# A change to a kernel

A Trainium2 kernel in raw Bass. Each change is traced through the code before it is run; then its result is given, and at the end why.

## The inputs

From the reference program:

~~~python
D_MODEL = 1024
BATCH = 1
SEQ = 256
DEPTH = 2
GRID_W = 64
CTX_LEN = 256
D_MIX = D_MODEL
HEAD_DIM = 64
ATT_W = D_MIX // 2
N_HEADS = ATT_W // HEAD_DIM
N_KV_HEADS = 2
GQA_GROUP = N_HEADS // N_KV_HEADS
KV_W = N_KV_HEADS * HEAD_DIM
CONV_W = D_MIX // 4
FOUR_W = D_MIX - ATT_W - CONV_W
FOUR_HEADS = 4
FOUR_HEAD_DIM = FOUR_W // FOUR_HEADS
CONV_K = 31
WINDOW = 128
BLOCK = 128
ROPE_BASE = 10000.0
EPS = 1e-6
NEG_INF = -1e30
SPLITS = (ATT_W, KV_W, KV_W, ATT_W, CONV_W, CONV_W, CONV_W, FOUR_W, FOUR_W)
IN_W = ATT_W + 2 * KV_W + ATT_W + 3 * CONV_W + 2 * FOUR_W
DEPTH_2 = 1
ROPE_THETA = 10000.0
RMS_EPS = 1e-6
Q_BLOCK = 128
A_HEADS = 8
A_KV_HEADS = 2
IDX_HEADS = 4
IDX_DIM = 64
TOPK_MAX = 256
B_PATTERNS = ((128, 1), (512, 4), (2048, 16))
B_N_GROUPS = 3
B_HEADS = 8
MEM_LEN = 256
M_HEADS = 4
M_HEAD_DIM = 128
BRANCH_WIDTH = 512
N_BRANCHES = 3
MOE_GROUPS = 4
EXPERTS_PER_GROUP = 4
N_EXPERTS = 16
MOE_TOPK = 2
EXPERT_HIDDEN = 512
IN_WIDTH = 6212
def setup_inputs(seed=0):
    out = dict(first_inputs(seed))
    for name, value in second_inputs(seed + 1).items():
        if name != "x":
            out[name + "_2"] = value
    return out
def setup_inputs(seed=0):
    import zlib
    import numpy as np
    out = dict(_drawn_inputs(seed))
    spreads = {}
    factors = {'attn_sink': 8.0,
     'conv_b': 3.333,
     'conv_ln_g': 4.75,
     'conv_ln_b': 3.989,
     'b_four': 4.503,
     'g_mem_2': 8.0,
     'b_gate_2': 2.725,
     'b_group_2': 29.84,
     'b_sub_2': 43.792,
     'g_final_2': 7.774,
     'g_ffn_2': 6.942}
    for name, (base, spread) in spreads.items():
        noise = np.random.default_rng([zlib.crc32(name.encode()), seed]).standard_normal(out[name].shape)
        drawn = base * np.exp(spread * noise) if base else spread * noise
        out[name] = jnp.asarray(drawn.astype(out[name].dtype))
    for name, factor in factors.items():
        out[name] = (out[name] * factor).astype(out[name].dtype)
    return out
~~~

## The kernel

This version passes the check below. Parts that the changes do not touch are left out, as marked.

~~~python
from contextlib import ExitStack
import numpy as np
import concourse.bass as bass
from concourse import mybir
ALU = mybir.AluOpType
ACT = mybir.ActivationFunctionType
AX = mybir.AxisListType
F32 = mybir.dt.float32
P = 128
D = 1024
KT = D // P
SEQ = 256
TT = SEQ // P
DEPTH = 2
HEADS, KVH, HD = 8, 2, 64
CONV_W, CONV_K = 256, 31
PAD = CONV_K // 2
N_EXP, EPG, TOPK = 16, 4, 64
NEG = -1e30
GONE = -3e38
EPS = 1e-6
CB, CA, KK, VV, QQ, FU, GA, GC, GF = 0, 2, 4, 5, 6, 10, 12, 16, 18
IN1 = 20
AQ, AK, AV, IQ, IK, BQ, BK, BV, MQ = 0, 4, 5, 6, 8, 9, 21, 33, 45
IN2 = 49
MK, MV = IN2, IN2 + 4
AT = {AQ + i: i for i in range(5)} | {IQ + i: 5 + i for i in range(3)} | {BQ + i: 8 + i for i in range(24)} \
    | {MQ + i: 32 + i for i in range(4)} | {MK + i: 36 + i for i in range(4)}
ADA = 24
N_HEAD_BLOCKS = DEPTH * (ADA + IN1 + KT) + IN2 + 8 + ADA + 12 + KT
PADDED = N_HEAD_BLOCKS + N_HEAD_BLOCKS % 2
UNIT = 2
SLOTS = 6
EXP_UNITS = 6
N_UNITS = PADDED // UNIT + N_EXP * EXP_UNITS
COL = {}
# ... lines 37 to 44 left out
N_COL = _n
# ... lines 46 to 65 left out
def constants():
# ... lines 67 to 74 left out
    def rope(c, table, half, pos_of):
# ... lines 76 to 81 left out
        for m in range(P):
            if m % (2 * half) < half:
                rot[m + half, m] = -1.0
            else:
                rot[m - half, m] = 1.0
        c[:, slice(*table["rot"])] = rot
# ... lines 88 to 108 left out
def build(nc, w_stream, x_in, mem_in, cols_in, wfour_in, wsmall_in, c0_in, c1_in, c2_in, out):
    ctx = ExitStack()
    with ctx:
        def sb(name, shape):
            return ctx.enter_context(nc.sbuf_tensor(name, shape, F32))
        def sem(name):
            return ctx.enter_context(nc.semaphore(name))
        ring = sb("ring", [P, SLOTS, UNIT, KT * P])
        X = sb("X", [P, 2, KT, SEQ])
        H = sb("H", [P, 2, KT, SEQ])
        PR = sb("PR", [P, 2 * IN1, SEQ])
        UN = sb("UN", [P, 4352])
        Y = sb("Y", [P, 16, SEQ])
        RS = sb("RS", [P, 512])
        RI = sb("RI", [P, 512])
        MOD = sb("MOD", [P, DEPTH, ADA, 2])
        GS = sb("GS", [P, KT, 2])
        SC = sb("SC", [P, KT, 2])
        cols = sb("cols", [P, N_COL])
        SK = sb("SK", [P, DEPTH * HEADS])
        ST = sb("ST", [P, 4, 4])
        O = sb("O", [P, 4, 512])
        S = sb("S", [P, 2, 772])
        PT = sb("PT", [P, 2, 768])
        SQ = sb("SQ", [P, 2, 512])
        RT = sb("RT", [P, 2, SEQ])
# ... lines 135 to 138 left out
        IW = sb("IW", [P, TT, 8])
        M8 = sb("M8", [P, TT, 8])
        RO = sb("RO", [P, TT, 96])
        CM = sb("CM", [P, TT, N_EXP])
        P1 = PR.rearrange("p (t s) n -> p t s n", s=2)
        YB = Y.rearrange("p (t s) n -> p t s n", s=2)
        U = UN[:, 0:1144].rearrange("p (t s n) -> p t s n", t=2, s=2)
        CV = UN[:, 1144:2168].rearrange("p (t s n) -> p t s n", t=2, s=2)
        FT = UN[:, 2168:3192].rearrange("p (t n) -> p t n", t=4)
        VT = UN[:, 3192:3704].rearrange("p (t n) -> p t n", t=4)
        H1 = H.rearrange("p s k n -> p (s k n)")
        CS = H1[:, 0:2048].rearrange("p (f s n) -> p f s n", f=2, s=2)
        FF = H1[:, 2048:3072].rearrange("p (f s n) -> p f s n", f=2, s=2)
        BVT = UN[:, 0:3072].rearrange("p (t n) -> p t n", t=TT)
        AVT = UN[:, 3072:3328].rearrange("p (t n) -> p t n", t=TT)
        MVT = UN[:, 3328:4352].rearrange("p (t n) -> p t n", t=TT)
        X1 = X[:, 1, :, :].rearrange("p k n -> p (k n)")
        DS = X1[:, 0:512].rearrange("p (t n) -> p t n", t=TT)
        MA = X1[:, 512:1024].rearrange("p (t n) -> p t n", t=TT)
        RL = X1[:, 1024:2048].rearrange("p (h n) -> p h n", h=4)
        E1 = PR.rearrange("p t n -> p (t n)")
        SG = E1[:, 0:512].rearrange("p (b n) -> p b n", b=2)
        HI = E1[:, 512:1536].rearrange("p (k n) -> p k n", k=4)
        CW = E1[:, 1536:1792]
        DG = E1[:, 1792:2048].rearrange("p (t n) -> p t n", t=TT)
        lin = [ctx.enter_context(nc.psum_tensor(f"lin{i}", [P, 512], F32)) for i in range(2)]
        aux = [ctx.enter_context(nc.psum_tensor(f"aux{i}", [P, 512], F32)) for i in range(2)]
        sc = ctx.enter_context(nc.psum_tensor("sc", [P, 2, 1024], F32))
        unit_in = [sem(f"unit_in{i}") for i in range(SLOTS)]
        unit_free = sem("unit_free")
        cols_in_s, x_in_s, consts_in, mem_in_s, c2_in_s, out_s = (
            sem(n) for n in ("cols_in", "x_in", "consts_in", "mem_in", "c2_in", "out_stored"))
        lin_ready, lin_taken = sem("lin_ready"), sem("lin_taken")
        aux_ready, aux_taken = sem("aux_ready"), sem("aux_taken")
        scores_ready, scores_taken = sem("scores_ready"), sem("scores_taken")
        bias_ready, probs_ready, sink_in, attn_out = (sem(n) for n in ("bias_ready", "probs_ready", "sink_in", "attn_out"))
        silu_c, sinks_ready, pads_ready = sem("silu_c"), sem("sinks_ready"), sem("pads_ready")
        sq_ready, sq_used = sem("sq_ready"), sem("sq_used")
        dve_step = sem("dve_step")
        roped, conv_done, conv_sq, conv_norm, conv_act = (
            sem(n) for n in ("roped", "conv_done", "conv_sq", "conv_norm", "conv_act"))
        idx_mask, merged, gains_ready = sem("idx_mask"), sem("merged"), sem("gains_ready")
        NORMS = ["l0", "l1", "fin1", "mix", "mem", "ffn", "fin2"]
        normed = {n: sem(f"normed_{n}") for n in NORMS}
        shifted = {n: sem(f"shifted_{n}") for n in ("l0", "l1")}
        route_a, route_b = sem("route_logits"), sem("route_exp")
        e_diag, e_cwp, e_cw, e_a, e_b, e_sg, e_hid, e_out, e_acc, e_pe = (
            sem(n) for n in ("e_diag", "e_cw_sum", "e_cw", "e_first", "e_second", "e_silu", "e_hidden",
                             "e_out", "e_added", "e_hidden_used"))
        def col(name, i=0, n=1):
            a = COL[name][0] + i
            return cols[:, a:a + n]
        def t0(name):
            return c0[:, slice(*C0[name])]
        def t1(name):
            return cb[:, slice(*C1[name])]
        def t2(name):
            return cb[:, slice(*C2[name])]
        def item(q, ks, mask, vs, o, scale, sink=None):
            return dict(q=q, ks=ks, mask=mask, vs=vs, o=o, scale=scale, sink=sink, w=sum(k.shape[-1] for k in ks))
        def layer_items(layer):
            found = []
            for s in range(2 if layer == 0 else 1):
                for h in range(HEADS):
                    g = h // (HEADS // KVH)
                    rows = slice(g * HD, g * HD + HD)
                    for t in range(TT):
                        q = P1[rows, QQ + h % 4, s, t * P:(t + 1) * P]
                        if s == 0:
                            ks, mask, js = [P1[rows, KK, :, :].rearrange("p s n -> p (s n)")], t1(f"band{t}"), range(4)
                        else:
                            ks, mask, js = [P1[rows, KK, 1, :]], t1("band0")[:, 256:512], (2, 3)
                        found.append(item(q, ks, mask, [VT[:, j, g * HD:g * HD + HD] for j in js],
                                          O[:, 2 * s + t, h * HD:h * HD + HD], HD ** -0.5, layer * HEADS + h))
            return found
        def branch_a():
            return [item(PR[g * HD:g * HD + HD, AT[AQ] + h % 4, t * P:(t + 1) * P],
                         [PR[g * HD:g * HD + HD, AT[AK], 0:P * (t + 1)]], MA[:, t, 0:P * (t + 1)],
                         [AVT[:, j, g * HD:g * HD + HD] for j in range(t + 1)],
                         O[:, t, h * HD:h * HD + HD], HD ** -0.5)
                    for h in range(HEADS) for g in [h // 4] for t in range(TT)]
        def branch_b():
            return [item(PR[0:HD, AT[BQ], 0:P], [PR[r, AT[BK] + 4 * g + h // 2, 0:P * (t + 1)] for g in range(3)],
                         t2(f"dil{t}"),
                         [BVT[:, j, (4 * g + h // 2) * P + r.start:(4 * g + h // 2) * P + r.start + HD]
                          for g in range(3) for j in range(t + 1)],
                         O[:, 2 + t, h * HD:h * HD + HD], HD ** -0.5)
                    | dict(qs=[PR[r, AT[BQ] + 4 * g + h // 2, t * P:(t + 1) * P] for g in range(3)])
                    for h in range(HEADS) for r in [slice(h % 2 * HD, h % 2 * HD + HD)] for t in range(TT)]
        def branch_m():
            return [item(PR[:, AT[MQ] + h, t * P:(t + 1) * P], [PR[:, AT[MK] + h, :]], t2("zero"),
                         [MVT[:, j, h * P:(h + 1) * P] for j in range(TT)], O[:, t, h * P:(h + 1) * P], P ** -0.5)
                    for h in range(4) for t in range(TT)]
        STAGES = {"l0": layer_items(0), "l1": layer_items(1), "a": branch_a(), "b": branch_b(), "m": branch_m()}
        first, scored_first, n, extra = {}, {}, 0, 0
        for name, items in STAGES.items():
            if name == "a":
                extra = TT
            first[name], scored_first[name] = n, n + extra
            n += len(items)
        IDX_TURN = first["a"]
        turn = {}
        T_LAST = {}
        V_TURN = {}
        block = ctx.enter_context(nc.Block())
        @block.tensor
        def _(pe):
            mm, tr = nc.tensor.matmul, nc.tensor.transpose
            at = {"lin": 0, "aux": 0, "block": 0, "step": 0, "sq": 0}
            def lin_bank(key=None):
                n = at["lin"]
                if n >= 2:
                    pe.wait_ge(lin_taken, n - 1)
                at["lin"] += 1
                if key is not None:
                    turn[key] = n
                return lin[n % 2]
            def aux_bank(key=None):
                n = at["aux"]
                if n >= 2:
                    pe.wait_ge(aux_taken, n - 1)
                at["aux"] += 1
                if key is not None:
                    turn[key] = n
                return aux[n % 2]
            def block_of_weights():
                b = at["block"]
                at["block"] += 1
                u = b // UNIT
                if b % UNIT == 0:
                    pe.wait_ge(unit_in[u % SLOTS], 16 * (u // SLOTS + 1))
                return ring[:, u % SLOTS, b % UNIT, :].rearrange("p (k m) -> p k m", m=P), b % UNIT == 0 and b > 0
            def product(dst, rhs, wait_k=None):
                w, frees = block_of_weights()
                for k in range(KT):
                    if wait_k:
                        wait_k(k)
                    m = mm(dst, w[:, k, :], rhs(k), start=k == 0, stop=k == KT - 1)
                    if k == 0 and frees:
                        m.then_inc(unit_free, 1)
                return m
            def mean_square(name, ns):
                bank = lin_bank(name)
                for k in range(KT):
                    pe.wait_ge(sq_ready, at["sq"] * KT + k + 1)
                    m = mm(bank[:, 0:ns * SEQ], t0("ones_d"), SQ[:, k % 2, 0:ns * SEQ], start=k == 0, stop=k == KT - 1)
                    m.then_inc(lin_ready if k == KT - 1 else sq_used, 1)
                at["sq"] += 1
            def modulation(layer):
                bank = lin_bank(("ada", layer))
                for t in range(ADA):
                    m = product(bank[:, 2 * t:2 * t + 2], lambda k: SC[:, k, :])
                m.then_inc(lin_ready, 1)
            def rotate(key, src, n_done):
                pe.wait_ge(lin_taken, n_done + 1)
                mm(aux_bank(("rot", key))[:, 0:SEQ], cb[:, 0:P], src, start=True, stop=True).then_inc(aux_ready, 1)
            def turn_tile(key, n_done, v, n):
                pe.wait_ge(lin_taken, n_done + 1)
                bank = aux_bank(("turn", key))
                for j in range(n):
                    m = tr(bank[:, j * P:(j + 1) * P], SQ[:, v % 2, j * P:(j + 1) * P], t0("ident"))
                m.then_inc(aux_ready, 1)
            def attention(name):
                items = STAGES[name]
                for i in range(len(items) + 2):
                    if i < len(items):
                        it, s = items[i], scored_first[name] + i
                        if s >= 2:
                            pe.wait_ge(scores_taken, s - 1)
                        a = 0
                        for j, k in enumerate(it["ks"]):
                            q = it["qs"][j] if "qs" in it else it["q"]
                            m = mm(sc[:, s % 2, a:a + k.shape[-1]], q, k, start=True, stop=True, skip_group_check=True)
                            a += k.shape[-1]
                        m.then_inc(scores_ready, 1)
                    if 1 <= i <= len(items):
                        it, g = items[i - 1], first[name] + i - 1
                        pe.wait_ge(probs_ready, g + 1)
                        nk = it["w"] // P
                        for j in range(nk):
                            if j % 4 == 0:
                                bank = lin_bank()
                            m = tr(bank[:, j % 4 * P:(j % 4 + 1) * P], S[:, g % 2, 1 + j * P:1 + (j + 1) * P], t0("ident"))
                            if j % 4 == 3 or j == nk - 1:
                                m.then_inc(lin_ready, 1)
                        T_LAST[g] = at["lin"] - 1
                    if i >= 2:
                        it, g = items[i - 2], first[name] + i - 2
                        pe.wait_ge(lin_taken, T_LAST[g] + 1)
                        V_TURN[g] = at["aux"]
                        bank = aux_bank()
                        nk = len(it["vs"])
                        for j, v in enumerate(it["vs"]):
                            m = mm(bank[:, 0:v.shape[-1]], PT[:, g % 2, j * P:(j + 1) * P], v, start=j == 0, stop=j == nk - 1)
                        m.then_inc(aux_ready, 1)
            def outputs_turned(name, key, base, ns):
                pe.wait_ge(attn_out, first[name] + len(STAGES[name]))
                for j in range(4):
                    bank = aux_bank((key, j))
                    for t in range(ns * TT):
                        m = tr(bank[:, t * P:(t + 1) * P], O[:, base + t, j * P:(j + 1) * P], t0("ident"))
                    m.then_inc(aux_ready, 1)
            pe.wait_ge(silu_c, 1)
            modulation(0)
            pe.wait_ge(consts_in, 4 * 16)
            for layer in range(DEPTH):
                L = f"l{layer}"
                ns = 2 if layer == 0 else 1
                mean_square(L, 2)
                later, v = None, 0
                for t in range(IN1):
                    both = layer == 0 or t in (KK, VV)
                    n = 512 if both else 256
                    bank = lin_bank((L, t))
                    product(bank[:, 0:n], (lambda k: H[:, 0:2, k, :]) if both else (lambda k: H[:, 0, k, :]),
                            (lambda k: pe.wait_ge(shifted[L], 2 * k + 2)) if t == 0 else None).then_inc(lin_ready, 1)
                    if later:
                        later()
                        later = None
                    if t == KK or QQ <= t < FU:
                        later = lambda t=t: rotate((L, t), P1[:, t, 0, :], turn[L, t])
                    elif t == VV or FU <= t < GA:
                        later = lambda t=t, v=v: turn_tile((L, t), turn[L, t], v, 4 if t == VV else ns * TT)
                        v += 1
                n = ns * SEQ
# ... lines 364 to 380 left out
                for f in range(2):
                    pe.wait_ge(aux_taken, turn[L, "dft", ns - 1, f] + 1)
                    bank = aux_bank((L, "mix", f))
                    mm(bank[:, 0:n], t1("bc"), CS[:, f, 0:ns, 0:256], start=True, stop=False)
                    mm(bank[:, 0:n], t1("bs"), CS[:, f, 0:ns, 256:512], start=False, stop=True).then_inc(aux_ready, 1)
                pe.wait_ge(aux_taken, turn[L, "mix", 1] + 1)
                for t in range(2):
# ... lines 388 to 405 left out
            for t in range(IN2):
                bank = lin_bank(("in2", t))
                product(bank[:, 0:SEQ], lambda k: H[:, 0, k, :],
                        (lambda k: pe.wait_ge(normed["mix"], k + 1)) if t == 0 else None).then_inc(lin_ready, 1)
                if later:
                    later()
# ... lines 412 to 436 left out
            for t in range(MK, MK + 8):
                bank = lin_bank(("in2", t))
                product(bank[:, 0:SEQ], lambda k: H[:, 1, k, :],
                        (lambda k: pe.wait_ge(normed["mem"], k + 1)) if t == MK else None).then_inc(lin_ready, 1)
                if later:
                    later()
# ... lines 443 to 462 left out
                    pe.wait_ge(aux_taken, turn["om", 3] + 1)
                for b in range(3):
                    w, frees = block_of_weights()
                    for i in range(2):
                        bank = aux_bank(("branch", 2 * mp + i, b))
                        for k in range(4):
                            m = mm(bank[:, 0:SEQ], w[:, 4 * i + k, :], Y[:, 4 * b + k, :], start=k == 0, stop=k == 3)
                            if frees and i == 0 and k == 0:
                                m.then_inc(unit_free, 1)
                        m.then_inc(aux_ready, 1)
            for t in range(KT):
                bank = aux_bank(("out2", t))
                product(bank[:, 0:SEQ], lambda k: H[:, 1, k, :],
                        (lambda k: pe.wait_ge(merged, k + 1)) if t == 0 else None).then_inc(aux_ready, 1)
            mean_square("ffn", 1)
            bank = aux_bank("route")
            for tt in range(TT):
                for k in range(KT):
                    pe.wait_ge(normed["ffn"], k + 1)
                    m = mm(bank[:, 20 * tt:20 * tt + 20], H[:, 0, k, tt * P:(tt + 1) * P], wsmall[:, k, 0:20],
                           start=k == 0, stop=k == KT - 1)
            m.then_inc(aux_ready, 1)
            pe.wait_ge(aux_taken, at["aux"])
            pe.wait_ge(lin_taken, at["lin"])
            base = PADDED // UNIT
            with pe.Fori(0, N_EXP) as e:
                def unit(j):
                    u = base + j
                    pe.wait_ge(unit_in[u % SLOTS], 16 * (u // SLOTS + 1) + 16 * e)
                    return ring[:, u % SLOTS, :, :]
                pe.wait_ge(e_diag, e + 1)
                for tt in range(TT):
                    m = mm(sc[:, 0, tt * P:(tt + 1) * P], t0("tri")[:, P:2 * P], DG[:, tt, :], start=True, stop=True,
                           skip_group_check=True)
                m.then_inc(e_cwp, 1)
                for t in range(4):
                    w = unit(t).rearrange("p b (k m) -> p b k m", m=P)
                    if t >= 2:
                        pe.wait_ge(e_sg, 4 * e + t - 1)
                    else:
                        pe.wait_ge(e_sg, 4 * e + t - 1 if False else 4 * e)
                    for k in range(KT):
                        m = mm(lin[t % 2][:, 0:SEQ], w[:, 0, k, :], H[:, 0, k, :], start=k == 0, stop=k == KT - 1)
                        if k == 0:
                            m.then_inc(unit_free, 1)
                    m.then_inc(e_a, 1)
                    pe.wait_ge(e_hid, 4 * e + max(t - 1, 0))
                    for k in range(KT):
                        m = mm(aux[t % 2][:, 0:SEQ], w[:, 1, k, :], H[:, 0, k, :], start=k == 0, stop=k == KT - 1)
                    m.then_inc(e_b, 1)
                pe.wait_ge(e_hid, 4 * e + 4)
                pe.wait_ge(e_acc, 4 * e)
                pe.wait_ge(e_cw, e + 1)
                for j in range(2):
                    w = unit(4 + j).rearrange("p b (i k m) -> p b i k m", m=P, i=2)
                    for b in range(2):
                        mp = 2 * j + b
                        for i in range(2):
                            for k in range(4):
                                m = mm(sc[:, mp // 2, mp % 2 * 512 + i * SEQ:mp % 2 * 512 + (i + 1) * SEQ], w[:, b, i, k, :],
                                       HI[:, k, :], start=k == 0, stop=k == 3, skip_group_check=True)
                                if b == 0 and i == 0 and k == 0:
                                    m.then_inc(unit_free, 1)
                        m.then_inc(e_out, 1)
            at["sq"] = at["sq"]
            bank = lin[0]
            turn["fin2"] = at["lin"]
            at["lin"] += 1
            for k in range(KT):
                pe.wait_ge(sq_ready, at["sq"] * KT + k + 1)
                m = mm(bank[:, 0:SEQ], t0("ones_d"), SQ[:, k % 2, 0:SEQ], start=k == 0, stop=k == KT - 1)
                m.then_inc(lin_ready if k == KT - 1 else sq_used, 1)
        @block.sync
        def _(sp):
            def load(u, slot):
                src = w_stream[u] if isinstance(u, int) else w_stream[bass.ds(u, 1)].rearrange("u p b n -> (u p) b n")
                sp.dma_start(ring[:, slot, :, :], src).then_inc(unit_in[slot], 16)
            rounds = N_UNITS // SLOTS
            for slot in range(SLOTS):
                load(slot, slot)
            with sp.Fori(1, rounds) as r:
                for slot in range(SLOTS):
                    sp.wait_ge(unit_free, SLOTS * r + slot - SLOTS + 1)
                    load(SLOTS * r + slot, slot)
            for u in range(rounds * SLOTS, N_UNITS):
                sp.wait_ge(unit_free, u - SLOTS + 1)
                load(u, u % SLOTS)
            sp.wait_ge(normed["fin2"], KT)
            sp.dma_start(out, H[:, 0, :, :]).then_inc(out_s, 16)
            sp.wait_ge(out_s, 16)
        @block.scalar
        def _(act):
            fn = nc.scalar.activation
            at = {"lin": 0, "sq": 0}
            def take():
                n = at["lin"]
                at["lin"] += 1
                act.wait_ge(lin_ready, n + 1)
                return lin[n % 2]
            def squares(name, src, ns, ready):
                for k in range(KT):
                    ready(k)
                    if k >= 2:
                        act.wait_ge(sq_used, (KT - 1) * at["sq"] + k - 1)
                    fn(SQ[:, k % 2, 0:ns * SEQ], src(k), ACT.Square).then_inc(sq_ready, 1)
                at["sq"] += 1
                if name == "mem":
                    act.wait_ge(normed["mix"], 1)
                fn(RS[:, 0:ns * SEQ], take()[:, 0:ns * SEQ], ACT.Sqrt, bias=col("eps")).then_inc(lin_taken, 1)
            def attention(name):
                items = STAGES[name]
                sinks = sum(x["sink"] is not None for n_, its in STAGES.items() for x in its if first[n_] < first[name])
                for i in range(len(items) + 1):
                    if i < len(items):
                        it, g = items[i], first[name] + i
                        act.wait_ge(bias_ready, g + 1)
                        lo = 1
                        if it["sink"] is not None:
                            sinks += 1
                            act.wait_ge(sink_in, sinks)
                            lo = 0
                        p = S[:, g % 2, lo:1 + it["w"]]
                        fn(p, p, ACT.Exp, bias=ST[:, g % 4, 1:2], scale=it["scale"],
                           accum_out=ST[:, g % 4, 2:3]).then_inc(probs_ready, 1)
                    if i >= 1:
                        it, g = items[i - 1], first[name] + i - 1
                        if g >= 2:
                            act.wait_ge(aux_ready, V_TURN[g - 2] + 1)
                        for a in range(0, it["w"], 512):
                            b = min(a + 512, it["w"])
                            fn(PT[:, g % 2, a:b], take()[:, 0:b - a], ACT.Copy).then_inc(lin_taken, 1)
            act.dma_start(cols[:, :], cols_in).then_inc(cols_in_s, 16)
# ... lines 595 to 602 left out
            for layer in range(DEPTH):
                L = f"l{layer}"
                ns = 2 if layer == 0 else 1
                last = (lambda k: None) if layer == 0 else (lambda k: act.wait_ge(aux_taken, turn["l0", "out", k] + 1))
                if layer == 0:
                    act.wait_ge(x_in_s, 16)
# ... lines 609 to 614 left out
                for t in range(IN1):
                    n = 2 if layer == 0 or t in (KK, VV) else 1
                    bank = take()[:, 0:n * SEQ]
                    if t == VV or FU <= t < GA:
                        if v >= 2:
                            act.wait_ge(aux_ready, turn["turn", (L, FU + v - 3 if v > 2 else VV)] + 1)
                        fn(SQ[:, v % 2, 0:n * SEQ], bank, ACT.Copy).then_inc(lin_taken, 1)
                        v += 1
                    else:
                        f = ACT.Sigmoid if t < CA else ACT.Silu if t >= GA else ACT.Copy
                        fn(P1[:, t, 0:n, :], bank, f).then_inc(lin_taken, 1)
                n = ns * SEQ
# ... lines 627 to 636 left out
            act.dma_start(X[:, 1, :, :], mem_in).then_inc(mem_in_s, 16)
            squares("mix", lambda k: X[:, 0, k, :], 1, lambda k: act.wait_ge(normed["fin1"], k + 1))
            squares("mem", lambda k: X[:, 1, k, :], 1, lambda k: act.wait_ge(mem_in_s, 16))
            v = 0
            turned = [AV] + list(range(BV, MQ)) + list(range(MV, MV + 4))
            for t in range(MV + 4):
                bank = take()[:, 0:SEQ]
                if t in turned:
                    if v >= 2:
                        act.wait_ge(aux_ready, turn["turn", ("in2", turned[v - 2])] + 1)
                    fn(SQ[:, v % 2, 0:SEQ], bank, ACT.Copy).then_inc(lin_taken, 1)
                    v += 1
                else:
                    fn(PR[:, AT[t], :], bank, ACT.Copy).then_inc(lin_taken, 1)
            for name in "abm":
                attention(name)
            for t in range(KT):
                for b in range(3):
                    fn(PR[:, 3 * t + b, :], take()[:, 0:SEQ], ACT.Sigmoid, bias=col("b_gate", b * KT + t)).then_inc(lin_taken, 1)
            squares("ffn", lambda k: X[:, 0, k, :], 1, lambda k: act.wait_ge(aux_taken, turn["out2", k] + 1))
            act.wait_ge(route_a, 1)
            for tt in range(TT):
                r = RO[:, tt, :]
                fn(r[:, 44:48], r[:, 0:4], ACT.Exp, bias=r[:, 24:25], accum_out=r[:, 25:26])
                fn(r[:, 26:27], r[:, 27:28], ACT.Exp, bias=r[:, 28:29]).then_inc(route_b, 1)
            with act.Fori(0, N_EXP) as e:
                for t in range(4):
                    act.wait_ge(e_a, 4 * e + t + 1)
                    act.wait_ge(e_hid, 4 * e + max(t - 1, 0))
                    fn(SG[:, t % 2, :], lin[t % 2][:, 0:SEQ], ACT.Silu).then_inc(e_sg, 1)
            act.wait_ge(e_acc, 4 * N_EXP)
            for k in range(KT):
                if k >= 2:
                    act.wait_ge(sq_used, (KT - 1) * at["sq"] + k - 1)
                fn(SQ[:, k % 2, 0:SEQ], X[:, 0, k, :], ACT.Square).then_inc(sq_ready, 1)
            act.wait_ge(lin_ready, at["lin"] + 1)
            fn(RS[:, 0:SEQ], lin[0][:, 0:SEQ], ACT.Sqrt, bias=col("eps")).then_inc(lin_taken, 1)
        @block.gpsimd
        def _(pool):
            nc.gpsimd.memset(U[:, :, :, 0:PAD], 0.0)
            nc.gpsimd.memset(U[:, :, :, PAD + SEQ:], 0.0).then_inc(pads_ready, 1)
            pool.wait_ge(sinks_ready, 1)
            n = 0
            for name in ("l0", "l1"):
                for i, it in enumerate(STAGES[name]):
                    g = first[name] + i
                    if g >= 2:
                        pool.wait_ge(probs_ready, g - 1)
                    nc.gpsimd.tensor_copy(S[:, g % 2, 0:1], SK[:, it["sink"]:it["sink"] + 1]).then_inc(sink_in, 1)
        @block.vector
        def _(dve):
            v = nc.vector
            at = {"aux": 0, "step": 0}
            def step(ins):
                at["step"] += 1
                ins.then_inc(dve_step, 1)
                return at["step"]
            def after(n):
                dve.wait_ge(dve_step, n)
            def take(key=None):
                n = at["aux"]
                assert key is None or turn[key] == n, (key, turn[key], n)
                at["aux"] += 1
                dve.wait_ge(aux_ready, n + 1)
                return aux[n % 2]
            def norm(name, src, dst, gain, ns):
                n = ns * SEQ
                dve.wait_ge(lin_taken, turn[name] + 1)
                after(step(v.reciprocal(RI[:, 0:n], RS[:, 0:n])))
                for k in range(KT):
                    for s in range(ns):
                        v.scalar_tensor_tensor(out=dst(k, s), in0=src(k, s), scalar=gain(k, s), in1=RI[:, s * SEQ:(s + 1) * SEQ],
                                               op0=ALU.mult, op1=ALU.mult).then_inc(normed[name], 1)
                dve.wait_ge(normed[name], ns * KT)
            def modulation(layer):
                dve.wait_ge(lin_taken, turn["ada", layer] + 1)
                for s in range(2):
                    n = step(v.tensor_tensor(MOD[:, layer, :, s], MOD[:, layer, :, s], col(f"b_ada{layer}", 0, ADA), ALU.add))
                return n
            def gains(layer, n):
                after(n)
                for s in range(2):
                    n = step(v.scalar_tensor_tensor(out=GS[:, :, s], in0=MOD[:, layer, KT:2 * KT, s], scalar=1.0,
                                                    in1=col(f"norm_g{layer}", 0, KT), op0=ALU.add, op1=ALU.mult))
                after(n)
            ropes = [0]
            def rope(key, x, cos, sin):
                b = ropes[0] % 2
                ropes[0] += 1
                bank = take(("rot", key))
                v.tensor_tensor(RT[:, b, :], bank[:, 0:SEQ], sin, ALU.mult).then_inc(aux_taken, 1)
                n = step(v.tensor_tensor(x, x, cos, ALU.mult))
                after(n)
                v.tensor_tensor(x, x, RT[:, b, :], ALU.add).then_inc(roped, 1)
            def attention(name):
                items = STAGES[name]
                for i in range(len(items) + 2):
                    if i < len(items):
                        it, s, g = items[i], scored_first[name] + i, first[name] + i
                        if g >= 2:
                            dve.wait_ge(lin_ready, T_LAST[g - 2] + 1)
                        dve.wait_ge(scores_ready, s + 1)
                        w, st = it["w"], ST[:, g % 4, :]
                        most = SK[:, it["sink"]:it["sink"] + 1] if it["sink"] is not None else -3e38
                        v.tensor_tensor_reduce(out=S[:, g % 2, 1:1 + w], in0=sc[:, s % 2, 0:w], in1=it["mask"], scale=1.0,
                                               scalar=most, op0=ALU.add, op1=ALU.max, accum_out=st[:, 0:1]).then_inc(scores_taken, 1)
                        dve.wait_ge(scores_taken, s + 1)
                        v.tensor_scalar(st[:, 1:2], st[:, 0:1], -it["scale"], None, ALU.mult).then_inc(bias_ready, 1)
                    if i >= 2:
                        it, g = items[i - 2], first[name] + i - 2
                        st = ST[:, g % 4, :]
                        dve.wait_ge(probs_ready, g + 1)
                        after(step(v.reciprocal(st[:, 3:4], st[:, 2:3])))
                        bank = take()
                        v.tensor_scalar(it["o"], bank[:, 0:it["o"].shape[-1]], st[:, 3:4], None, ALU.mult).then_inc(attn_out, 1)
                        dve.wait_ge(attn_out, g + 1)
                        v.sem_inc(aux_taken, 1)
            dve.wait_ge(cols_in_s, 16)
            v.tensor_scalar(SK[:, :], col("sink", 0, 16), float(HD) ** 0.5, None, ALU.mult).then_inc(sinks_ready, 1)
            n_mod = modulation(0)
            for layer in range(DEPTH):
                L = f"l{layer}"
                ns = 2 if layer == 0 else 1
                n = ns * SEQ
                gains(layer, n_mod)
                if layer == 0:
                    dve.wait_ge(x_in_s, 16)
                norm(L, lambda k, s: X[:, s, k, :], lambda k, s: H[:, s, k, :], lambda k, s: GS[:, k, s:s + 1], 2)
                dve.wait_ge(lin_taken, turn[L, CA + 1] + 1)
                dve.wait_ge(pads_ready, 1)
                last = {}
                for t in range(2):
                    last[t] = step(v.tensor_tensor(U[:, t, 0:ns, PAD:PAD + SEQ], P1[:, CA + t, 0:ns, :], P1[:, CB + t, 0:ns, :], ALU.mult))
                taps = [(k, t) for k in range(CONV_K) for t in range(2)]
                def conv(n_taps):
                    for _ in range(min(n_taps, len(taps))):
                        k, t = taps.pop(0)
                        after(last[t])
                        w, u = col(f"conv_w{layer}", t * CONV_K + k), U[:, t, 0:ns, k:k + SEQ]
                        if k == 0:
                            ins = v.tensor_scalar(CV[:, t, 0:ns, :], u, w, col(f"conv_b{layer}", t), ALU.mult, ALU.add)
                        else:
                            ins = v.scalar_tensor_tensor(out=CV[:, t, 0:ns, :], in0=u, scalar=w, in1=CV[:, t, 0:ns, :],
                                                         op0=ALU.mult, op1=ALU.add)
                        if taps:
                            last[t] = step(ins)
                        else:
                            ins.then_inc(conv_done, 1)
                for t in [KK, VV, QQ, QQ + 1, QQ + 2, QQ + 3, FU, FU + 1]:
# ... lines 786 to 789 left out
                    elif t >= FU:
                        bank = take(("turn", (L, t)))
                        v.tensor_copy(FT[:, 0:2 * ns, (t - FU) * P:(t - FU + 1) * P],
                                      bank[:, 0:n].rearrange("p (j n) -> p j n", n=P)).then_inc(aux_taken, 1)
                    else:
                        dve.wait_ge(lin_taken, turn[L, t] + 1)
                        rope((L, t), P1[:, t, 0, :], t1("cos"), t1("sin"))
                conv(len(taps))
                bank = take((L, "mean"))
                for t in range(2):
# ... lines 800 to 838 left out
            def plain(name, src, dst, gain):
                norm(name, lambda k, s: src[:, k, :], lambda k, s: dst[:, k, :], lambda k, s: col(gain, k), 1)
# ... lines 841 to 846 left out
            for t in range(MV + 4):
# ... lines 848 to 862 left out
                if t == BQ + 1:
                    rounds = []
                    for tt in range(TT):
# ... lines 866 to 868 left out
                        for h in range(4):
                            a = h % 2 * 512 + h // 2 * w
                            ins = v.tensor_scalar(RL[:, h, 0:w], sc[:, s % 2, a:a + w], 0.0, IW[:, tt, h:h + 1], ALU.max, ALU.mult)
                            n = step(ins) if h < 3 else None
                        ins.then_inc(scores_taken, 1)
                        dve.wait_ge(scores_taken, s + 1)
# ... lines 875 to 879 left out
                if BQ + 1 <= t < BQ + 1 + TOPK // 8:
                    for tt in range(TT):
                        x = DS[:, tt, 0:P * (tt + 1)]
                        after(step(v.max(M8[:, tt, :], x)))
                        after(step(v.match_replace(x, M8[:, tt, :], x, GONE)))
                if t == BQ + 1 + TOPK // 8:
# ... lines 886 to 921 left out
            def link(ins):
                after(step(ins))
            def first_max(out_, x, top, r):
                link(v.tensor_reduce(top, x, AX.X, ALU.max))
                link(v.tensor_scalar(r[:, 80:84], x, top, None, ALU.is_ge))
                link(v.tensor_tensor_scan(r[:, 84:88], r[:, 88:92], r[:, 80:84], 0.0, ALU.mult, ALU.add))
                link(v.scalar_tensor_tensor(out=out_, in0=r[:, 84:88], scalar=1.0, in1=r[:, 80:84], op0=ALU.is_le, op1=ALU.mult))
            for tt in range(TT):
                r = RO[:, tt, :]
                link(v.memset(r[:, 88:92], 1.0))
                first_max(r[:, 32:36], r[:, 0:4], r[:, 20:21], r)
                link(v.tensor_scalar(r[:, 24:25], r[:, 20:21], -1.0, None, ALU.mult))
                link(v.tensor_scalar(r[:, 36:40], r[:, 4:8], r[:, 32:33], None, ALU.mult))
                for g in range(1, 4):
                    link(v.scalar_tensor_tensor(out=r[:, 36:40], in0=r[:, 4 + 4 * g:8 + 4 * g], scalar=r[:, 32 + g:33 + g],
                                                in1=r[:, 36:40], op0=ALU.mult, op1=ALU.add))
                first_max(r[:, 48:52], r[:, 36:40], r[:, 21:22], r)
                link(v.tensor_scalar(r[:, 28:29], r[:, 21:22], -1.0, None, ALU.mult))
                link(v.scalar_tensor_tensor(out=r[:, 40:44], in0=r[:, 48:52], scalar=NEG, in1=r[:, 36:40], op0=ALU.mult, op1=ALU.add))
                first_max(r[:, 52:56], r[:, 40:44], r[:, 27:28], r)
            v.memset(RO[:, 0, 92:93], 0.0).then_inc(route_a, 1)
            for tt in range(TT):
                r = RO[:, tt, :]
                dve.wait_ge(route_b, tt + 1)
                link(v.tensor_scalar(r[:, 56:57], r[:, 26:27], 1.0, r[:, 25:26], ALU.add, ALU.mult))
                link(v.reciprocal(r[:, 57:58], r[:, 56:57]))
                link(v.tensor_scalar(r[:, 58:59], r[:, 26:27], r[:, 57:58], None, ALU.mult))
                link(v.tensor_scalar(r[:, 60:64], r[:, 48:52], r[:, 57:58], None, ALU.mult))
                link(v.scalar_tensor_tensor(out=r[:, 60:64], in0=r[:, 52:56], scalar=r[:, 58:59], in1=r[:, 60:64],
                                            op0=ALU.mult, op1=ALU.add))
                for g in range(4):
                    link(v.tensor_scalar(CM[:, tt, 4 * g:4 * g + 4], r[:, 60:64], r[:, 32 + g:33 + g], None, ALU.mult))
            with dve.Fori(0, N_EXP) as e:
                dve.wait_ge(e_cwp, e)
                for tt in range(TT):
                    ins = v.tensor_scalar(DG[:, tt, :], t0("ident"), CM[:, tt, bass.ds(e, 1)], None, ALU.mult)
                ins.then_inc(e_diag, 1)
                dve.wait_ge(e_cwp, e + 1)
                v.tensor_copy(CW, sc[:, 0, 0:SEQ]).then_inc(e_cw, 1)
                dve.wait_ge(e_cw, e + 1)
                for t in range(4):
                    dve.wait_ge(e_sg, 4 * e + t + 1)
                    v.tensor_tensor(SG[:, t % 2, :], SG[:, t % 2, :], CW, ALU.mult).then_inc(e_pe, 1)
                    dve.wait_ge(e_b, 4 * e + t + 1)
                    dve.wait_ge(e_pe, 4 * e + t + 1)
                    v.tensor_tensor(HI[:, t, :], aux[t % 2][:, 0:SEQ], SG[:, t % 2, :], ALU.mult).then_inc(e_hid, 1)
                for mp in range(4):
                    dve.wait_ge(e_out, 4 * e + mp + 1)
                    x = X[:, 0, 2 * mp:2 * mp + 2, :].rearrange("p k n -> p (k n)")
                    v.tensor_tensor(x, sc[:, mp // 2, mp % 2 * 512:mp % 2 * 512 + 512], x, ALU.add).then_inc(e_acc, 1)
                dve.wait_ge(e_acc, 4 * e + 4)
            plain("fin2", X[:, 0], H[:, 0], "g_final")
def tiles_of(w, n):
    return w.reshape(KT, P, n, P).transpose(2, 1, 0, 3).reshape(n, P, KT * P)
def pairs_of(w):
    n = w.shape[1] // 256
    return w.reshape(4, P, n, 2, P).transpose(2, 1, 3, 0, 4).reshape(n, P, KT * P)
def per_feature(v):
    return v.reshape(-1, P).T
def kernel(**inputs):
    import concourse.bacc as bacc
    from concourse.bass_utils import run_bass_kernel_spmd
    a = {k: np.asarray(v) for k, v in inputs.items()}
    grouped = np.concatenate([np.arange(h * HD, h * HD + HD) for t in range(4) for h in (t, t + 4)])
    o = np.cumsum([0, 512, 128, 128, 512, 256, 256, 256, 256, 256])
    q, k, v, ga, ca, cbb, gc, fu, gf = (np.arange(o[i], o[i + 1]) for i in range(9))
    in1 = np.concatenate([cbb, ca, k, v, q[grouped], fu, ga, gc, gf])
    o = np.cumsum([0, 512, 128, 128, 256, 64, 4, 1536, 1536, 1536, 512])
    aq, ak, av, iq, ik, iw, bq, bk, bv, mq = (np.arange(o[i], o[i + 1]) for i in range(10))
    in2 = np.concatenate([aq[grouped], ak, av, iq, ik, ik, bq, bk, bv, mq])
    stream = [tiles_of(a["w_ada"][0], ADA), tiles_of(a["w_in"][0][:, in1], IN1), tiles_of(a["w_ada"][1], ADA),
              tiles_of(a["w_out"][0], KT), tiles_of(a["w_in"][1][:, in1], IN1), tiles_of(a["w_out"][1], KT),
              tiles_of(a["w_in_2"][0][:, in2], IN2), tiles_of(a["w_mem_kv_2"][0], 8)]
    gates = tiles_of(a["w_gate_2"][0], ADA)
    branches = [pairs_of(a["w_branch_2"][0, b]) for b in range(3)]
    for mp in range(4):
# ... lines 998 to 1000 left out
    stream.append(np.zeros((PADDED - N_HEAD_BLOCKS, P, KT * P), np.float32))
    for e in range(N_EXP):
        w1, w3 = tiles_of(a["w1_2"][0, e], 4), tiles_of(a["w3_2"][0, e], 4)
        stream.append(np.stack([w1, w3], 1).reshape(8, P, KT * P))
# ... lines 1005 to 1007 left out
    def put(name, x):
        cols[:, slice(*COL[name])] = x
# ... lines 1010 to 1031 left out
    c0, c1, c2 = constants()
    nc = bacc.Bacc("TRN2", target_bir_lowering=False, num_devices=1)
    arrays, args = {}, []
    for name, x in (("w_stream", w_stream), ("x_in", x_in), ("mem_in", mem_in), ("cols_in", cols), ("wfour_in", wfour),
                    ("wsmall_in", small), ("c0_in", c0), ("c1_in", c1), ("c2_in", c2)):
        arrays[name] = np.ascontiguousarray(x)
        args.append(nc.dram_tensor(name, x.shape, F32, kind="ExternalInput").ap())
    args.append(nc.dram_tensor("out", (P, KT, SEQ), F32, kind="ExternalOutput").ap())
# ... lines 1040 to 1044 left out
~~~

## The check

Each version is built for the chip and then run in the instruction-level simulator with its race detector on. The run must end, and the outputs must be finite and agree with the reference within bounds. A version can fail by a data race, a semaphore race, a deadlock, NaN or inf, wrong values, a read of memory that it has not written, or a refusal by the build. The simulator fills memory that was never written with NaN and refuses most reads of bytes that still belong to an earlier tile.

## Change 1, to the kernel above

~~~diff
--- before.py
+++ after.py
@@ -171,7 +171,7 @@
         lin_ready, lin_taken = sem("lin_ready"), sem("lin_taken")
         aux_ready, aux_taken = sem("aux_ready"), sem("aux_taken")
         scores_ready, scores_taken = sem("scores_ready"), sem("scores_taken")
-        bias_ready, probs_ready, sink_in, attn_out = (sem(n) for n in ("bias_ready", "probs_ready", "sink_in", "attn_out"))
+        bias_ready, probs_ready, sink_in = (sem(n) for n in ("bias_ready", "probs_ready", "sink_in"))
         silu_c, sinks_ready, pads_ready = sem("silu_c"), sem("sinks_ready"), sem("pads_ready")
         sq_ready, sq_used = sem("sq_ready"), sem("sq_used")
         dve_step = sem("dve_step")
@@ -332,7 +332,7 @@
                             m = mm(bank[:, 0:v.shape[-1]], PT[:, g % 2, j * P:(j + 1) * P], v, start=j == 0, stop=j == nk - 1)
                         m.then_inc(aux_ready, 1)
             def outputs_turned(name, key, base, ns):
-                pe.wait_ge(attn_out, first[name] + len(STAGES[name]))
+                pe.wait_ge(aux_taken, V_TURN[first[name] + len(STAGES[name]) - 1] + 1)
                 for j in range(4):
                     bank = aux_bank((key, j))
                     for t in range(ns * TT):
@@ -485,6 +485,7 @@
             pe.wait_ge(aux_taken, at["aux"])
             pe.wait_ge(lin_taken, at["lin"])
             base = PADDED // UNIT
+            pe.sem_inc(e_cwp, 1)
             with pe.Fori(0, N_EXP) as e:
                 def unit(j):
                     u = base + j
@@ -497,21 +498,18 @@
                 m.then_inc(e_cwp, 1)
                 for t in range(4):
                     w = unit(t).rearrange("p b (k m) -> p b k m", m=P)
-                    if t >= 2:
-                        pe.wait_ge(e_sg, 4 * e + t - 1)
-                    else:
-                        pe.wait_ge(e_sg, 4 * e + t - 1 if False else 4 * e)
+                    pe.wait_ge(e_sg, 4 * e + max(t - 1, 0) + 1)
                     for k in range(KT):
                         m = mm(lin[t % 2][:, 0:SEQ], w[:, 0, k, :], H[:, 0, k, :], start=k == 0, stop=k == KT - 1)
                         if k == 0:
                             m.then_inc(unit_free, 1)
                     m.then_inc(e_a, 1)
-                    pe.wait_ge(e_hid, 4 * e + max(t - 1, 0))
+                    pe.wait_ge(e_hid, 4 * e + max(t - 1, 0) + 1)
                     for k in range(KT):
                         m = mm(aux[t % 2][:, 0:SEQ], w[:, 1, k, :], H[:, 0, k, :], start=k == 0, stop=k == KT - 1)
                     m.then_inc(e_b, 1)
-                pe.wait_ge(e_hid, 4 * e + 4)
-                pe.wait_ge(e_acc, 4 * e)
+                pe.wait_ge(e_hid, 4 * e + 5)
+                pe.wait_ge(e_acc, 4 * e + 1)
                 pe.wait_ge(e_cw, e + 1)
                 for j in range(2):
                     w = unit(4 + j).rearrange("p b (i k m) -> p b i k m", m=P, i=2)
@@ -524,7 +522,6 @@
                                 if b == 0 and i == 0 and k == 0:
                                     m.then_inc(unit_free, 1)
                         m.then_inc(e_out, 1)
-            at["sq"] = at["sq"]
             bank = lin[0]
             turn["fin2"] = at["lin"]
             at["lin"] += 1
@@ -659,12 +656,13 @@
                 r = RO[:, tt, :]
                 fn(r[:, 44:48], r[:, 0:4], ACT.Exp, bias=r[:, 24:25], accum_out=r[:, 25:26])
                 fn(r[:, 26:27], r[:, 27:28], ACT.Exp, bias=r[:, 28:29]).then_inc(route_b, 1)
+            act.sem_inc(e_sg, 1)
             with act.Fori(0, N_EXP) as e:
                 for t in range(4):
                     act.wait_ge(e_a, 4 * e + t + 1)
-                    act.wait_ge(e_hid, 4 * e + max(t - 1, 0))
+                    act.wait_ge(e_hid, 4 * e + max(t - 1, 0) + 1)
                     fn(SG[:, t % 2, :], lin[t % 2][:, 0:SEQ], ACT.Silu).then_inc(e_sg, 1)
-            act.wait_ge(e_acc, 4 * N_EXP)
+            act.wait_ge(e_acc, 4 * N_EXP + 1)
             for k in range(KT):
                 if k >= 2:
                     act.wait_ge(sq_used, (KT - 1) * at["sq"] + k - 1)
@@ -748,9 +746,7 @@
                         dve.wait_ge(probs_ready, g + 1)
                         after(step(v.reciprocal(st[:, 3:4], st[:, 2:3])))
                         bank = take()
-                        v.tensor_scalar(it["o"], bank[:, 0:it["o"].shape[-1]], st[:, 3:4], None, ALU.mult).then_inc(attn_out, 1)
-                        dve.wait_ge(attn_out, g + 1)
-                        v.sem_inc(aux_taken, 1)
+                        v.tensor_scalar(it["o"], bank[:, 0:it["o"].shape[-1]], st[:, 3:4], None, ALU.mult).then_inc(aux_taken, 1)
             dve.wait_ge(cols_in_s, 16)
             v.tensor_scalar(SK[:, :], col("sink", 0, 16), float(HD) ** 0.5, None, ALU.mult).then_inc(sinks_ready, 1)
             n_mod = modulation(0)
@@ -951,16 +947,18 @@
                                             op0=ALU.mult, op1=ALU.add))
                 for g in range(4):
                     link(v.tensor_scalar(CM[:, tt, 4 * g:4 * g + 4], r[:, 60:64], r[:, 32 + g:33 + g], None, ALU.mult))
+            dve.sem_inc(e_hid, 1)
+            dve.sem_inc(e_acc, 1)
             with dve.Fori(0, N_EXP) as e:
-                dve.wait_ge(e_cwp, e)
+                dve.wait_ge(e_cwp, e + 1)
                 for tt in range(TT):
                     ins = v.tensor_scalar(DG[:, tt, :], t0("ident"), CM[:, tt, bass.ds(e, 1)], None, ALU.mult)
                 ins.then_inc(e_diag, 1)
-                dve.wait_ge(e_cwp, e + 1)
+                dve.wait_ge(e_cwp, e + 2)
                 v.tensor_copy(CW, sc[:, 0, 0:SEQ]).then_inc(e_cw, 1)
                 dve.wait_ge(e_cw, e + 1)
                 for t in range(4):
-                    dve.wait_ge(e_sg, 4 * e + t + 1)
+                    dve.wait_ge(e_sg, 4 * e + t + 2)
                     v.tensor_tensor(SG[:, t % 2, :], SG[:, t % 2, :], CW, ALU.mult).then_inc(e_pe, 1)
                     dve.wait_ge(e_b, 4 * e + t + 1)
                     dve.wait_ge(e_pe, 4 * e + t + 1)
@@ -969,7 +967,7 @@
                     dve.wait_ge(e_out, 4 * e + mp + 1)
                     x = X[:, 0, 2 * mp:2 * mp + 2, :].rearrange("p k n -> p (k n)")
                     v.tensor_tensor(x, sc[:, mp // 2, mp % 2 * 512:mp % 2 * 512 + 512], x, ALU.add).then_inc(e_acc, 1)
-                dve.wait_ge(e_acc, 4 * e + 4)
+                dve.wait_ge(e_acc, 4 * e + 5)
             plain("fin2", X[:, 0], H[:, 0], "g_final")
 def tiles_of(w, n):
     return w.reshape(KT, P, n, P).transpose(2, 1, 0, 3).reshape(n, P, KT * P)
~~~

### Trace

1. Hunks in order.
   - `attn_out` is dropped from the semaphore list.
   - `outputs_turned` on PE now waits on `aux_taken` at `V_TURN[last]+1`; it reads `O`.
   - `pe.sem_inc(e_cwp, 1)` is placed before the expert loop.
   - In the PE loop the thresholds on `e_sg`, `e_hid` and `e_acc` change. They guard `lin`, `aux`, `HI` and `sc`.
   - `at["sq"] = at["sq"]` is removed; it has no effect.
   - ACT gains `act.sem_inc(e_sg, 1)`; its `e_hid` wait rises by 1, and its `e_acc` wait becomes 65.
   - DVE attention: the `tensor_scalar` into `O` increments `aux_taken` itself. The wait on `attn_out` and the `v.sem_inc` go away.
   - DVE experts: `sem_inc` on `e_hid` and on `e_acc`; thresholds on `e_cwp`, `e_sg` and `e_acc` rise by 1.

2. Removal of `attn_out`. The printed users were the wait in `outputs_turned`, the increment and the DVE wait, and all three are changed. Left-out lines hold no visible use and cannot be judged here.

3. Does `aux_taken` still count one per bank? Old: `tensor_scalar` incremented `attn_out`, then a wait, then `sem_inc(aux_taken)`. New: one increment on the instruction. For each item `take()` advances by one and `aux_taken` by one, so the count is unchanged. The PSUM skill page says an increment attached to an engine instruction fires on its completion, so both the read of `bank` and the write of `it["o"]` are over when the count rises. PE reuses the bank after `pe.wait_ge(aux_taken, n - 1)`: for n=2 it needs 1, which is turn 0 taken. No bank conflict opens.

4. Is `O` complete when PE transposes it? PE runs `attention(name)` with its trips up to `len(items)+1`; on the last, `V_TURN[g] = at["aux"]` is set before `aux_bank()` advances it, for g = `first + len - 1`. That is exactly the key read by `V_TURN[first[name] + len(STAGES[name]) - 1]`. For `l0`, len is 2·8·2 = 32, so the key is 31. If the turn is n, the wait is n+1. The value n+1 needs n+1 increments, one per turn 0..n. The printed increments of `aux_taken` all come from DVE, whose queue is strict FIFO by the skill pages, and the last one is that of item 31. Items 0 to 30 come earlier in the same count. So the wait covers every row of `O` that the stage writes. For `l1` the key is 47, for `a` 63, for `b` 79, for `m` 87. The key is missing only if `outputs_turned` is traced before its stage; its call sites are left out, but its old wait would have had PE wait on work not yet issued by itself in such an order.

5. Could this wait deadlock? DVE's take of item `len-1` waits on `aux_ready` from the matmul that PE issued before this wait, and on `probs_ready`, already required by PE for the transposes. Neither needs anything PE does later. The wait ends.

6. Does DVE lose an ordering through the removed wait? The `tensor_scalar` reads `st[:, 3:4]`, made visible by `after(step(v.reciprocal(...)))`, which stays. Its slot is g%4. The next write of column 3 in that slot is the reciprocal of g+4, four trips later. In between DVE issues the reciprocals of g+1 to g+3 and waits on each through `dve_step`, later completions on the same FIFO engine. Columns 0 and 1 of the slot are rewritten at trip g+4, two trips after the read, and are other bytes. ACT writes column 2 of g+4 only after `bias_ready` of g+4; the reciprocal of g that reads column 2 has been waited for by then. `O` is not read by any printed DVE line. Nothing else used that wait.

7. The offset scheme. For each of four semaphores one extra increment comes before the loop, so every wait must rise by exactly 1.
   - `e_cwp`: DVE `e` → `e+1`, `e+1` → `e+2`. Trip 0: the first wait needs 1 (the seed), the second needs 2 (the `tri` matmul). Trip 15: 16 and 17; total 17.
   - `e_sg`: PE old thresholds for t=0..3 are 4e, 4e, 4e+1, 4e+2. New: `4*e + max(t-1,0) + 1` gives 4e+1, 4e+1, 4e+2, 4e+3. DVE `4e+t+1` → `4e+t+2`. All move by 1.
   - `e_hid`: PE `max(t-1,0)` → `+1`, `4e+4` → `4e+5`, ACT `+1`. All move by 1.
   - `e_acc`: PE `4e` → `4e+1`, DVE `4e+4` → `4e+5`, ACT 64 → 65. All move by 1.

   `e_diag`, `e_a`, `e_b`, `e_cw`, `e_pe` and `e_out` have no seed and no change.

8. Trip e=0 by hand. PE: `aux_taken` and `lin_taken` drained, seeds `e_cwp`=1, waits `e_diag` 1. DVE: after routing, seeds `e_hid`=1 and `e_acc`=1, passes `e_cwp` 1, writes `DG`, sets `e_diag`=1. PE makes `sc`, `e_cwp`=2; then t=0 needs `e_sg` 1 (ACT's seed), fills `lin[0]`, `e_a`=1; `e_hid` 1 is the seed, fills `aux[0]`, `e_b`=1. ACT needs `e_a` 1 and `e_hid` 1, writes `SG[0]`, `e_sg`=2. DVE passes `e_cwp` 2, copies `CW`, passes `e_sg` 2, multiplies, passes `e_b` 1, writes `HI[0]`, `e_hid`=2. t=2 on PE needs `e_sg` 2, meaning ACT has drained `lin[0]`, then `e_hid` 2, meaning `aux[0]` was read. t=3 needs 3 and 3. Then `e_hid` 5 means all four `HI` columns. `e_acc` 1 passes by the seed; four `e_out`, DVE brings `e_acc` to 5.

9. Middle and last trips. e=7: PE t=0 needs `e_sg` 29 = 1+28, all earlier silus; `e_hid` 29; `e_acc` 29 before overwriting `sc` outputs. DVE's `e_cwp` wait is 8 = seed plus seven, so `DG` is overwritten after the seventh `tri` product. e=15: `e_hid` 65 and `e_acc` 65 at the end, equal to 1+64. ACT's 65 releases the final squares only after the last add into `X`.

10. Can a seed and a loop increment meet a wait in either order? `e_cwp`: the first matmul increment needs `e_diag` 1, which needs `e_cwp` 1, the seed. `e_sg`: the first silu needs `e_a` 1, which needs PE past `e_sg` 1. `e_hid`: the first `HI` needs `e_b` 1, which needs PE past `e_hid` 1. `e_acc`: the first add needs `e_out` 1, which needs PE past `e_acc` 1. Each seed is forced first by its own waiter, and each semaphore has a single engine incrementing it.

11. Is a seed a false completion signal? The PSUM page warns that a sequencer increment can fire while an earlier engine instruction runs. PE's seed comes after `aux_taken` and `lin_taken` waits. DVE's seeds come after the last `link`, which waits on `dve_step`. ACT's may fire while its last routing Exp runs, but `e_sg`=1 only lets PE write `lin[0]`, already drained by `lin_taken`; DVE learns of that Exp from `route_b`. The old first-trip thresholds were 0 in these places, and the order needed on trip 0 comes from those other waits.

12. Is the seed reachable? ACT increments `route_b` twice before its seed and needs only `route_a`; DVE gives `route_a` before waiting on `route_b`. PE's two drains are met by DVE's route take and ACT's Sqrt. No cycle. `sem_inc` was already called on the Vector engine; on PE and ACT it is the same sequencer operation.

13. Weighing. The riskiest new access is PE's transpose read of `O` under `aux_taken`; it is closed by `.then_inc(aux_taken, 1)` on the write itself together with the `V_TURN[...] + 1` threshold. The seeds balance in every threshold printed. What remains is unseen use of a removed or shifted semaphore in left-out lines. The forecast is a pass.

Verdict before the run: it passes the check (chance of passing: 91 in 100).

### Result

The version passed the check.

## Why change 1 passed

A near version failed with a data race:

~~~text
RaceCondition: Single-core race (core 0)
WRITE(PR) without proper synchronization with prior op WRITE(PR) which is DVE instruction #1038, but this WRITE is only synchronized with DVE instructions through #1036.
Prior Instruction I-7255 : DVE TensorTensor wait:S[e_silu]>=R[DVE_tmp_7252] out=[dt.float32@PR_set:[[10240, 128], [1, 256]]] in=[dt.float32@PR_set:[[10240, 128], [1, 256]], dt.float32@PR_set+1536:[[10240, 128], [1, 256]]] op=AluOpType.mult  update:S[e_hidden_used]++1
[cut]
~~~

From that version to this one:

~~~diff
--- before.py
+++ after.py
@@ -172,5 +172,5 @@
         aux_ready, aux_taken = sem("aux_ready"), sem("aux_taken")
         scores_ready, scores_taken = sem("scores_ready"), sem("scores_taken")
-        bias_ready, probs_ready, sink_in, attn_out = (sem(n) for n in ("bias_ready", "probs_ready", "sink_in", "attn_out"))
+        bias_ready, probs_ready, sink_in = (sem(n) for n in ("bias_ready", "probs_ready", "sink_in"))
         silu_c, sinks_ready, pads_ready = sem("silu_c"), sem("sinks_ready"), sem("pads_ready")
         sq_ready, sq_used = sem("sq_ready"), sem("sq_used")
@@ -333,5 +333,5 @@
                         m.then_inc(aux_ready, 1)
             def outputs_turned(name, key, base, ns):
-                pe.wait_ge(attn_out, first[name] + len(STAGES[name]))
+                pe.wait_ge(aux_taken, V_TURN[first[name] + len(STAGES[name]) - 1] + 1)
                 for j in range(4):
                     bank = aux_bank((key, j))
@@ -747,7 +747,5 @@
                         after(step(v.reciprocal(st[:, 3:4], st[:, 2:3])))
                         bank = take()
-                        v.tensor_scalar(it["o"], bank[:, 0:it["o"].shape[-1]], st[:, 3:4], None, ALU.mult).then_inc(attn_out, 1)
-                        dve.wait_ge(attn_out, g + 1)
-                        v.sem_inc(aux_taken, 1)
+                        v.tensor_scalar(it["o"], bank[:, 0:it["o"].shape[-1]], st[:, 3:4], None, ALU.mult).then_inc(aux_taken, 1)
             dve.wait_ge(cols_in_s, 16)
             v.tensor_scalar(SK[:, :], col("sink", 0, 16), float(HD) ** 0.5, None, ALU.mult).then_inc(sinks_ready, 1)
@@ -961,5 +959,5 @@
                 dve.wait_ge(e_cw, e + 1)
                 for t in range(4):
-                    dve.wait_ge(e_sg, 4 * e + t + 1)
+                    dve.wait_ge(e_sg, 4 * e + t + 2)
                     v.tensor_tensor(SG[:, t % 2, :], SG[:, t % 2, :], CW, ALU.mult).then_inc(e_pe, 1)
                     dve.wait_ge(e_b, 4 * e + t + 1)
~~~

Four semaphores gain one seed increment before the expert loop, so each wait on them must rise by one. The easiest to miss is the DVE line `dve.wait_ge(e_sg, 4 * e + t + 2)`. With ACT's seed, trip e=0, t=0 needs 2: seed plus the first Silu, so the multiply into `SG[:, t % 2, :]` follows ACT's write.

The near version kept `4 * e + t + 1`, whose first value, 1, the seed alone meets. DVE could multiply slot 0 before ACT had written it, and ACT's `e_hid` wait of 1 is met by DVE's own seed, which comes before the multiply. The message names a DVE `TensorTensor` on `PR`, waiting on `e_silu`, with input `+1536` (`CW`) and update `e_hidden_used`: that multiply. The unordered write is ACT's Silu into the same slot, the only printed write to `SG` from another engine; it is synchronized only through DVE #1036, not #1038. That semaphores alone order engines is stated by the Trainium skill's architecture page; the counts come from the code.

The other difference, `attn_out` merged into `aux_taken`, is sound: the increment rides on the instruction that reads the bank and writes `O`, and the Trainium skill's PSUM page says it fires on completion.

The trace in hindsight. The forecast was right. Step 7 decided it, listing `4e+t+1` → `4e+t+2` for DVE, and step 8 showed by hand that DVE "passes `e_sg` 2" only after ACT's first Silu. One step overstates: step 11 says that `e_sg`=1 only lets PE write `lin[0]`, but at e=0 the threshold is 1 for t=1 too, so the seed also opens `lin[1]`; the same `lin_taken` wait had drained that bank, so the conclusion stands. The recount holds: item keys 31, 47, 63, 79, 87; at e=7 thresholds 29 and `e_cwp` 8; final 65 for `e_sg`, `e_hid`, `e_acc` and 17 for `e_cwp`. Step 12's "DVE's route take" and step 4's call order of `outputs_turned` rest on left-out lines, as does step 2 for other uses of `attn_out`. The pass settles those doubts for the simulator; the chip was not run.

To carry over. When a semaphore gets a seed increment before a loop, recount every wait on it on every engine, and test on the first trip whether the seed alone can meet a wait meant for a producer's write.
